# Three attention and recurrence layers with feed-forwards over 512 tokens

A Trainium2 kernel in Tile, and a series of changes to it. Each change is traced through the code, then its result is given.

The kernel keeps the activation as eight [128, 512] SBUF tiles `x` and runs three mixers, each followed by a feed-forward. `Stream` brings in weights as 128 by 128 tiles, TensorE projects into PSUM banks named by tag, and VectorE and ScalarE carry out norms, softmaxes and evacuations, with GpSimd taking part of the SBUF arithmetic. `ahead` and `boundary` compute projections early and leave their banks in `st.ready`, from which `proj` pops the oldest first. Score matrices of two heads go into `pairs`, a PSUM tile two banks wide that lives for the rest of the kernel. Tile orders conflicting accesses to a tile by the order of the code, and, once all buffers of a tag are taken, a tagged tile's first write waits until an earlier tile of the tag has been released.

## The inputs

The reference program's inputs, by name, type and shape:

~~~text
x: float32 [1, 512, 1024]
norm_mix_pre: float32 [1, 1024]
norm_mix_post: float32 [1, 1024]
norm_ffn_pre: float32 [1, 1024]
norm_ffn_post: float32 [1, 1024]
w_in: float32 [1, 1024, 2560]
rel_bias: float32 [32, 8]
sinks: float32 [1, 8]
rwkv_shift_mix: float32 [1, 1792]
w0: float32 [1, 512]
w_decay_up: float32 [1, 64, 512]
a0: float32 [1, 512]
w_iclr_up: float32 [1, 64, 512]
w_gate_up: float32 [1, 128, 512]
k_k: float32 [1, 512]
k_a: float32 [1, 512]
r_k: float32 [1, 8, 64]
ln_x_g: float32 [1, 512]
ln_x_b: float32 [1, 512]
w_out: float32 [1, 1024, 1024]
w_ffn_up: float32 [1, 1024, 8192]
conv_w: float32 [1, 3, 8192]
conv_b: float32 [1, 8192]
w_ffn_down: float32 [1, 4096, 1024]
positions_2: int32 [1, 512]
attn_norm_2: float32 [2, 1024]
ffn_norm_2: float32 [2, 1024]
final_norm_2: float32 [1024]
ev_w_in_2: float32 [1, 1024, 3080]
ev_fgate_b_2: float32 [1, 8]
ev_lambda_q1_2: float32 [1, 64]
ev_lambda_k1_2: float32 [1, 64]
ev_lambda_q2_2: float32 [1, 64]
ev_lambda_k2_2: float32 [1, 64]
ev_subln_2: float32 [1, 128]
ev_w_out_2: float32 [1, 1024, 1024]
od_w_in_2: float32 [1, 1024, 2516]
od_kv_norm_2: float32 [1, 128]
od_w_uk_2: float32 [1, 128, 8, 48]
od_w_uv_2: float32 [1, 128, 8, 64]
od_w_out_2: float32 [1, 1024, 1024]
ffn_w_in_2: float32 [2, 1024, 5632]
ffn_conv_w_2: float32 [2, 3, 5632]
ffn_conv_b_2: float32 [2, 5632]
ffn_w_out_2: float32 [2, 2816, 1024]
~~~

## The kernel

This version passes the check below. Parts that the changes do not touch are left out, as marked.

~~~python
import math
from contextlib import ExitStack, contextmanager
import numpy as np
import concourse.bass as bass
import concourse.tile as tile
from concourse import mybir
from concourse._compat import with_exitstack
F32 = mybir.dt.float32
F32R = mybir.dt.float32r
BF16 = mybir.dt.bfloat16
I32 = mybir.dt.int32
AF = mybir.ActivationFunctionType
OP = mybir.AluOpType
AX = mybir.AxisListType
PSUM = bass.MemoryType.PSUM
DRAM = bass.MemoryType.DRAM
CFG = {'order': 'D0 PK A0 D1 Q0 Q1 I0 A1 I1 J0 B0 Q2 S0 Q3 D2 A2 J1 I2 S1 B1 S2 J2 D3 s0 S3 A3 I3 r1 J3 s2 s1 B2 s3 B3 r0 r2 r3 F', 'inv': 'VVVV', 'rt': 'G', 'bt': 'G', 'bh': 'G', 'kh': 'G', 'kk': 'V', 't1': 'V', 'th': 'G', 'at': 'A', 'ti': 'A', 'sh': 'V', 'bb': 'bbbs', 'ob': 'onno', 'fa': 2, 'oa': 2, 'yc': [1, 1], 'xc': [1, 1], 'xa': ['GVGGGGVV', 'GVGGVGGV'], 'ev': 0, 'mb': 'qqb', 'fb': 'qqb', 'rc': 1, 'xm': [('ld', 'cs', 'th', 'dec')], 'xf': [('z', 'z', 'z', 'z')], 'mp': 'on', 'fp': 'os', 'rkv': 5, 'wo0': 0, 'wo1': 0, 'up': 0, 'wi': 0, 'spare': '', 'ahead': 'bno|a', 'hpi': 200, 'uact': 'A'}
P = 128
S = 512
D = 1024
NB = 4
HD = 64
NEG = -1e30
GONE = -3e38
KAPPA = math.exp(-0.5)
ROT = 16
INV_FREQ = np.array([1.0, 0.1939227432012558, 0.03760603070259094, 0.007292664609849453,
                     0.0014142135623842478, 0.00027424818836152554, 5.3182957344688475e-05,
                     1.0313385246263351e-05], np.float32)
TWO_PI_PARTS = (6.25, 0.033203125, -1.8e-05)
FFN1 = dict(nf=32, chunks=((0, 16), (16, 32)))
FFN2 = dict(nf=22, chunks=((0, 11), (11, 22)))
F1 = {"z": 4, "za": 2, "zu": 2, "u": 3, "gh": 16, "gl": 16, "acc": 8}
F2 = {"z": 4, "za": 2, "zu": 2, "u": 3, "gh": 13, "gl": 13, "acc": 8}
M2 = {"ot": 7, "cT": 4, "aq": 2, "ak": 2, "avt": 2, "p": 4, "pT": 3, "PT": 4, "on": 2, "pre": 2}
M3 = {"ot": 4, "pre": 2, "rtmp": 1, "isc": 3, "irl": 1, "selb": 3, "kf": 4, "vd": 4, "PT": 3,
      "sq": 1, "sk": 1, "svt": 2, "e": 3, "sg": 3, "cq": 4, "w3": 3}
GLOBAL = {"x": 8, "hh": 8, "hl": 8, "nsq": 2, "bc": 1}
BANKS = dict(q=2, b=1, n=1, a=1, o=1)
PAIRS = 1
PV = {}
def _pv_layout():
    at = 0
    for name, n in (("n_mix_pre", 8), ("n_mix_post", 8), ("n_ffn_pre", 8), ("n_ffn_post", 8), ("shift", 14),
                    ("w0", 4), ("a0", 4), ("k_k", 4), ("k_a", 4), ("r_k", 4), ("ln_g", 4), ("ln_b", 4),
                    ("attn_n0", 8), ("attn_n1", 8), ("ffn_n0", 8), ("ffn_n1", 8), ("final", 8),
                    ("subln", 1), ("kvn", 1), ("cw1", 256), ("cw2", 176), ("cw3", 176)):
        PV[name] = at
        at += n
    return at
NPV = _pv_layout()
class K:
    def __init__(self, tc, ctx, dbg):
        self.tc, self.nc, self.dbg = tc, tc.nc, dbg or {}
        self.c = ctx.enter_context(tc.tile_pool(name="cst", bufs=1))
        self.xp = ctx.enter_context(tc.tile_pool(name="xp", bufs=1))
        self.w = ctx.enter_context(tc.tile_pool(name="w", bufs=1))
        self.ps = ctx.enter_context(tc.tile_pool(name="ps", bufs=1, space=PSUM))
        self.dr = ctx.enter_context(tc.tile_pool(name="dr", bufs=1, space=DRAM))
        self.n = self.nq = self.nt = self.ns = 0
        self.pairs = None
        self.held = False
        self.spread = False
    @contextmanager
    def phase(self, name, bufs):
        with self.tc.tile_pool(name=name, bufs=1) as self.t:
            self.bufs = bufs
            yield
    def slot(self, name, shape=(P, S), dt=F32, tag=None):
        self.n += 1
        tag = tag or name
        if tag in GLOBAL:
            return self.xp.tile(list(shape), dt, name=f"{name}_{self.n}", tag=tag, bufs=GLOBAL[tag])
        return self.t.tile(list(shape), dt, name=f"{name}_{self.n}", tag=tag, bufs=self.bufs.get(tag, 1))
    def small(self, name, n, dt=F32):
        self.n += 1
        return self.t.tile([P, n], dt, name=f"{name}_{self.n}", tag="s_" + name, bufs=self.bufs.get("s_" + name, 2))
    def bank(self, tag):
        if tag == "s":
            return self.pss()
        if PAIRS == 2 and tag in "ab":
            return self.pairs[1][:, "ab".index(tag)]
        self.n += 1
        return self.ps.tile([P, S], F32, name=f"{tag}_{self.n}", tag=tag, bufs=BANKS[tag])
    def psq(self):
        self.nq += 1
        return self.bank("b" if self.spread and not self.held and self.nq % 3 == 0 else "q")
    def pss(self):
        self.ns += 1
        if self.pairs is None:
            return self.p1.tile([P, S], F32, name=f"s_{self.ns}", tag="s", bufs=2)
        return self.pairs[0][:, self.ns % 2]
    def pair(self):
        self.ns += 1
        return self.pairs[self.ns % PAIRS]
    def pstr(self, tag="tr"):
        if tag == "tr":
            self.nt += 1
            tag = "n" if self.held else "na"[self.nt % 2]
        return self.bank(tag)
    def pso(self):
        return self.bank("o")
    def const(self, name, ap, dt=F32):
        t = self.c.tile(list(ap.shape), ap.dtype, name=name)
        self.nc.sync.dma_start(t, ap)
        if dt != ap.dtype:
            u = self.c.tile(list(ap.shape), dt, name=name + "c")
# ... lines 108 to 110 left out
    def dump(self, name, ap):
        if name in self.dbg:
            self.nc.sync.dma_start(self.dbg[name], ap)
    def split(self, x, name):
        nc = self.nc
        hi, lo = self.slot(name + "h", dt=F32R), self.slot(name + "l", dt=F32R)
        nc.scalar.activation(hi, x, AF.Copy)
        nc.vector.tensor_tensor(lo, x, hi.bitcast(F32), op=OP.subtract)
        return hi, lo
# ... lines 120 to 130 left out
    def bcast_rows(self, y, ptag="tr"):
        q = self.pstr(ptag)
        for b in range(y.shape[1]):
            self.nc.tensor.transpose(q[:, b * P:(b + 1) * P], y[:, b:b + 1].to_broadcast([P, P]), self.ident)
        return q
# ... lines 136 to 148 left out
    def sums(self, ss, b0, heads):
        for b in range(heads[0].shape[1] // P):
            for i, sq in enumerate(heads):
                self.nc.tensor.matmul(ss[:, b0 + b:b0 + b + 1], sq[:, b * P:(b + 1) * P], self.ones[:, 0:1],
                                      start=(i == 0), stop=(i == len(heads) - 1))
    def inv_norm(self, ss, nb, n, eps, ptag="tr"):
        v = self.small("v", nb)
        self.nc.vector.tensor_scalar(v, ss[:, :nb], 1.0 / n, eps, op0=OP.mult, op1=OP.add)
        return self.bcast_rows(self.rsqrt(v, nb), ptag)
    def inv_rms(self, xs, eps, ptag="tr", chains=1, spare=None):
        ss = self.pstr(ptag)
        nb = xs[0].shape[1] // P
        self.sums(ss, 0, self.squares(xs, chains, spare))
        return self.inv_norm(ss, nb, len(xs) * P, eps, ptag)[:, :nb * P]
    def scaled_tiles(self):
        return [(self.slot("hh", dt=F32R), self.slot("hl", dt=F32R)) for _ in range(8)]
    def scale(self, x, t, gm, cols=(0, S)):
        nc = self.nc
        c0, c1 = cols
        hi, lo = (u[:, c0:c1] for u in t)
        nc.scalar.activation(hi, x[:, c0:c1], AF.Identity, scale=gm)
        nc.vector.scalar_tensor_tensor(lo, x[:, c0:c1], gm, hi.bitcast(F32), op0=OP.mult, op1=OP.subtract)
    def scaled(self, xs, g):
        out = self.scaled_tiles()
        for m, x in enumerate(xs):
            self.scale(x, out[m], self.pv[:, g + m:g + m + 1])
        return out
    def rstd(self, xs, ptag="tr", chains=1, spare=None):
        return self.keep(self.inv_rms(xs, 1e-6, ptag, chains, spare))
    def keep(self, q):
        bc = self.slot("bc")
        self.nc.scalar.activation(bc, q, AF.Copy)
        return bc
    def stream(self, ap):
        return Stream(self, ap)
    def dense(self, q, st, rhs):
        self.denses([q], [st], rhs)
# ... lines 186 to 197 left out
    def proj(self, st, rhs):
        if st.ready:
            return st.ready.pop(0)
        q = self.psq()
        self.dense(q, st, rhs)
        return q
    def ahead(self, st, rhs, n, banks=()):
        for q in [self.psq() for _ in range(n)] + [self.bank(b) for b in banks]:
            self.dense(q, st, rhs)
            st.ready.append(q)
    def to_rows(self, x, name, ptag="tr"):
# ... lines 209 to 214 left out
        return o
    def ffn(self, x, h, up, down, cw, nf, chunks, act, done, bc=None, parts=((0, S),), mid=None, before=None, after=None):
        nc = self.nc
        if bc is None:
# ... lines 219 to 264 left out
class Stream:
    def __init__(self, k, ap):
        self.pool = 0
        self.k, self.ap, self.i, self.cur, self.ready, self.raw, self.units = k, ap, 0, None, [], None, []
    def fetch(self):
        k = self.k
        k.n += 1
        raw = k.w.tile([P, 8, P], F32, name=f"raw_{k.n}", tag="raw", bufs=3)
        k.nc.sync.dma_start(raw, self.ap[self.i // 8 + len(self.units)])
        self.raw = raw
    def take(self):
        r = self.i % 8
        if r == 0:
            self.cur = self.units.pop(0) if self.units else self.unit()
        self.i += 1
        n = 8 // len(self.cur[0])
        return tuple(w[r // n][:, r % n] for w in self.cur)
    def prepare(self, slots):
        for tags in slots:
            self.units.append(self.unit(tags))
    def unit(self, tags=None):
# ... lines 286 to 291 left out
        else:
            hi = [k.w.tile([P, 8, P], F32R, name=f"wh_{k.n}", tag="wh", bufs=2)]
            lo = [k.w.tile([P, 8, P], F32R, name=f"wl_{k.n}", tag="wl", bufs=2)]
# ... lines 295 to 301 left out
HALVES = ((0, S // 2), (S // 2, S))
# ... lines 303 to 305 left out
    def apply():
        for m in range(8):
            yc, xc = y[m], x[m][:, cols[0]:cols[1]]
            nc.vector.scalar_tensor_tensor(yc, yc, k.pv[:, g + m:g + m + 1], bc, op0=OP.mult, op1=OP.mult)
            (nc.vector if CFG["xa"][i][m] == "V" else nc.gpsimd).tensor_tensor(xc, xc, yc, op=OP.add)
            k.scale(x[m], h[m], k.pv[:, g2 + m:g2 + m + 1], cols)
    return apply
def boundary(k, x, h, st, applies, banks, tags, post, more=None):
# ... lines 314 to 316 left out
    for i, cols in enumerate(HALVES):
# ... lines 318 to 320 left out
        if more:
            more(cols)
        heads.append(k.squares([t[:, c0:c1] for t in x], CFG["xc"][i], tags[i]))
    st.ready += qs
    ss = k.pstr()
    for i in range(2):
        k.sums(ss, 2 * i, heads[i])
    bc = k.keep(k.inv_norm(ss, 4, D, 1e-6))
    k.ahead(st, h, 0, post)
    return bc
M1 = {"u": 2, "rkv": 5, "bon": 2, "aab": 2, "vt": 2, "bht": 2, "kht": 2, "ar": 2, "RT": 1, "rq": 2, "rwo": 2,
      "sws": 2, "swp": 2, "swq": 4, "F": 2, "ST": 3, "s_hw0": 1, "s_om": 1, "s_ha0": 1, "s_hka": 1, "s_pc": 2}
def first_block(k, I, ctx):
    with k.phase("m1", dict(M1, rkv=CFG["rkv"])), k.tc.tile_pool(name="ps1", bufs=1, space=PSUM) as k.p1:
        x, h, up, bc = first_mixer(k, I)
    ps2 = ctx.enter_context(k.tc.tile_pool(name="ps2", bufs=1, space=PSUM))
    k.pairs = [ps2.tile([P, 2, S], F32, name=f"s{i}") for i in range(PAIRS)]
    for m in range(8):
        k.dump(f"x1_{m}", x[m])
    nc = k.nc
    k.c = ctx.enter_context(k.tc.tile_pool(name="cst2", bufs=1))
    with k.phase("f1", F1):
        y, applies, nxt, carry = [], [], [], []
        def done(m, q, acc, cols):
            nc.vector.tensor_tensor(acc, acc, q, op=OP.add)
            if cols == HALVES[0]:
                y.append([acc])
            else:
                y[m].append(acc)
        def mid():
            rope_tables(k, I, "z")
            carry.append(gate_weights(k, I))
        def before(i):
            if i == 1:
                nxt.append(k.stream(I["ev_w_in"]))
                nxt[1].pool = CFG["ev"]
                nxt[1].prepare(CFG["xf"])
        def after(i, cols):
            if i == 0:
                nxt.append(k.scaled_tiles())
            applies.append(post_add(k, x, [t[i] for t in y], PV["n_ffn_post"], 1e-6, cols, nxt[0], PV["attn_n0"], i))
        down = k.stream(I["w_ffn_down"])
        k.ffn(x, h, up, down, PV["cw1"], act=AF.Gelu_apprx_tanh, done=done, bc=bc, parts=HALVES, mid=mid, before=before, after=after, **FFN1)
        h, st = nxt
        q = k.pss()
        bc = boundary(k, x, h, st, applies, CFG["fb"], ("zu", "u"), CFG["fp"], lambda cols: gate_dense(k, q, carry[0], h, cols))
    for m in range(8):
        k.dump(f"x2_{m}", x[m])
    return x, h, st, bc, q
# ... lines 370 to 378 left out
def gate_dense(k, q, wz, h, cols):
    c0, c1 = cols
    for kk in range(8):
        for i in range(2):
            k.nc.tensor.matmul(q[:, c0:c1], wz[:, kk], h[kk][i][:, c0:c1], start=(kk == 0 and i == 0), stop=(kk == 7 and i == 1))
def load_x(k, I):
    x = []
    for m in range(8):
        t = k.slot("x")
        k.nc.sync.dma_start(t, I["x"][:, m])
        x.append(t)
    return x
def first_mixer(k, I):
    nc = k.nc
    pv = k.pv
    C = 64
    def pcol(name, i):
        return pv[:, PV[name] + i:PV[name] + i + 1]
# ... lines 397 to 426 left out
    nc.sync.dma_start(msk, I["c_rw"])
    oT, SW = {}, {}
    def swa_proj():
        SW["k"] = evac(k, k.proj(st, h), "swk", hbc)
        v = evac(k, k.proj(st, h), "u", hbc)
        SW["v"] = k.to_rows(v, "swv", "a")
    def swa_q(j):
        SW["q", j] = evac(k, k.proj(st, h), "swq", hbc, 0.125)
    def swa_table():
        oh, rb = k.slot("sws"), k.small("rb", 8)
        nc.gpsimd.dma_start(oh[:32, :384], I["c_onehot"])
        nc.gpsimd.dma_start(rb[:32], I["rel_bias"])
        q = k.pstr("a")
        nc.tensor.matmul(q[:8, :384], rb[:32, :8], oh[:32, :384], start=True, stop=True)
        wm = k.slot("sws")
        nc.gpsimd.dma_start(wm[:8, :384], I["c_win"])
        vec = k.slot("swp")
        nc.vector.tensor_tensor(vec[:8, :384], q[:8, :384], wm[:8, :384], op=OP.add)
        scr = k.dr.tile([8, 384], F32, name="relscr")
        nc.gpsimd.dma_start(scr, vec[:8, :384])
        J = k.slot("J", (P, P))
        nc.gpsimd.dma_start(J, I["c_rev"])
        sk = k.small("sink", 8)
        nc.gpsimd.dma_start(sk, I["sinks"].partition_broadcast(P))
        SW.update(sink=sk, J=J, scr=scr)
    def shifted(i, name):
        q = k.proj(st, h)
        u = k.slot("u")
        nc.vector.tensor_tensor(u, q, hbc, op=OP.mult)
        y = k.slot(name)
        nc.scalar.activation(y, u, AF.Identity, scale=om[:, i:i + 1])
        nc.vector.scalar_tensor_tensor(y[:, 1:], u[:, :S - 1], pcol("shift", i), y[:, 1:], op0=OP.mult, op1=OP.add)
        return y
    swa_table()
    z = shifted(12, "z")
    nc.scalar.activation(z[0:64], z[0:64], AF.Tanh)
    sg = shifted(13, "sg")
    nc.scalar.activation(sg, sg, AF.Tanh, scale=0.5)
    nc.vector.tensor_scalar(sg, sg, 0.5, 0.5, op0=OP.mult, op1=OP.add)
    R = {}
    def E(n, i=0):
        return dict(V=nc.vector, G=nc.gpsimd, A=nc.scalar)[CFG[n][i]]
    def chunks(t):
        return t.rearrange("p (c t) -> p c t", t=C)
    DP = {}
    def stage_d(j):
        DP[j] = shifted(j, "rkv"), shifted(4 + j, "rkv"), shifted(8 + j, "rkv")
    def stage_a(j):
# ... lines 475 to 551 left out
        X = [k.slot("x", (P, 4, 2, 64)) for _ in range(2)]
        q = k.pss()
        at = cs
        (nc.scalar.activation(chunks(at), at3, AF.Copy) if CFG["at"] == "A" else E("at").tensor_copy(chunks(at), at3))
        for b in range(NB):
            nc.tensor.transpose(q[:, b * P:(b + 1) * P], at[:, b * P:(b + 1) * P], k.ident)
        q2 = k.pss()
        for c in range(2):
            cs_ = slice(64 * c, 64 * c + 64)
            for u in range(8):
                nc.tensor.matmul(q2[cs_, u * 64:(u + 1) * 64], aak[cs_, u], vt[cs_, u * 64:(u + 1) * 64], start=True, stop=True)
        for i in range(2):
            nc.scalar.activation(X[i][:, :, 0], q[:, i * 256:(i + 1) * 256].rearrange("p (u d) -> p u d", d=64), AF.Copy)
            nc.scalar.activation(X[i][:, :, 1], q2[:, i * 256:(i + 1) * 256].rearrange("p (u d) -> p u d", d=64), AF.Copy)
        R[j] = dict(aab=aab, aq=aq, vt=vt, bht=bht, kht=kht, X=X, ar=ar, bon=bon, pc=pc)
    def inverse_rows(j):
        s2 = k.dr.tile([4, 32, 8, 32], F32, name=f"s2_{j}")
        M, T = k.slot("invm", (P, 32, 32)), k.slot("invt", (P, 8, 32))
        (nc.scalar.activation(T, tinit, AF.Copy) if CFG["ti"] == "A" else E("ti").tensor_copy(T, tinit))
        for g in range(4):
            i = g % 2
            nc.vector.transpose(out=M[32 * g:32 * g + 32], in_=R[j]["aab"][32 * g:32 * g + 32, :, 32 * i:32 * i + 32]
                                .rearrange("r u c -> r c u")[:, :, None, :].to_broadcast([32, 32, 4, 8]))
        tmp = k.slot("invp", (P, 256))
        for s in range(31):
            a, t = s // 4 + 1, 31 - s
            tv = tmp[:, :a * t].rearrange("p (a t) -> p a t", t=t)
            E("inv", j).tensor_tensor(tv, T[:, :a, s:s + 1].to_broadcast([P, a, t]),
                                    M[:, s + 1:, s:s + 1].rearrange("p t o -> p o t").to_broadcast([P, a, t]), op=OP.mult)
            E("inv", j).tensor_tensor(T[:, :a, s + 1:], T[:, :a, s + 1:], tv, op=OP.add)
        for g in range(4):
            nc.sync.dma_start(s2[g].rearrange("(i g) u c -> (g u) i c", g=4), T[32 * g:32 * g + 32])
        RT = k.slot("RT", (P, 8, P))
        nc.gpsimd.memset(RT, 0.0)
        for s4 in range(4):
            nc.sync.dma_start(RT[32 * s4:32 * s4 + 32, :, 32 * s4:32 * s4 + 32], s2[s4])
        R[j]["RT"] = RT
    def b_bank(j):
        return CFG["bb"][j]
    def o_bank(j):
        return CFG["ob"][j]
    def inverse_join(j):
# ... lines 594 to 604 left out
        Q = k.slot("rq", (P, 8, 32))
# ... lines 606 to 619 left out
    RW = {}
    F = [k.slot("F", (P, 4, P)) for _ in range(2)]
    for f in F:
        nc.gpsimd.memset(f, 0.0)
    def stage_b(j):
        r = R[j]
        aq, vt, bht, kht, ar = r["aq"], r["vt"], r["bht"], r["kht"], r["ar"]
        WU = r["X"]
# ... lines 628 to 702 left out
        nc.gpsimd.tensor_tensor(t, t, r["bon"], op=OP.add)
        q = k.pstr(b_bank(j))
        nc.tensor.matmul(q, gup[:, j * P:(j + 1) * P], sg, start=True, stop=True)
        nc.vector.tensor_tensor(t, t, q, op=OP.mult)
        k.dump(f"rw{j}", t)
        RW[j] = t
    def swa(j):
        kt, vt, qt = SW["k"], SW["v"], SW["q", j]
        rv = k.slot("sws", (P, 2, 256))
        for g in range(2):
            src = SW["scr"][j + 4 * g]
            nc.gpsimd.dma_start(rv[:, g], bass.AP(tensor=src.tensor, offset=src.offset, ap=[[1, P], [1, 256]]))
        q = k.pstr("a")
        nc.tensor.matmul(q, SW["J"], rv.rearrange("p g k -> p (g k)"), start=True, stop=True)
        bias = k.slot("swb", (P, 2, 256))
        nc.scalar.activation(bias, q.rearrange("p (g k) -> p g k", g=2), AF.Copy)
        sk = SW["sink"][:, j:j + 5:4]
        es, ls = k.small("es", 8), k.small("ls", 8)
        o = k.pso()
        def probs(b):
            k0 = max(b - 1, 0)
            nk = (b + 1 - k0) * P
            s = k.slot("sws", (P, 2, 256))
            for g in range(2):
                gs = slice(64 * g, 64 * g + 64)
                q = k.pstr("a")
                nc.tensor.matmul(q[:, :nk], qt[gs, b * P:(b + 1) * P], kt[gs, k0 * P:k0 * P + nk], start=True, stop=True)
                nc.vector.tensor_tensor(s[:, g, :nk], q[:, :nk], bias[:, g, 256 - nk:], op=OP.add)
            mx = k.small("mx", 2)
            nc.vector.tensor_reduce(mx, s[:, :, :nk], axis=AX.X, op=OP.max)
            nc.vector.tensor_tensor(mx, mx, sk, op=OP.max)
            nc.vector.tensor_scalar(mx, mx, -1.0, None, op0=OP.mult)
            nc.vector.tensor_tensor(es[:, 2 * b:2 * b + 2], mx, sk, op=OP.add)
            for g in range(2):
                i = 2 * b + g
                nc.scalar.activation(s[:, g, :nk], s[:, g, :nk], AF.Exp, bias=mx[:, g:g + 1], accum_out=ls[:, i:i + 1])
            return s
        def values(b, s):
            k0 = max(b - 1, 0)
            nn = b + 1 - k0
            nk = nn * P
            q = k.pstr("a")
            for g in range(2):
                for kb in range(nn):
                    nc.tensor.transpose(q[:, (g * nn + kb) * P:(g * nn + kb + 1) * P], s[:, g, kb * P:(kb + 1) * P], k.ident)
            pT = k.slot("swp")
            nc.scalar.activation(pT[:, :2 * nk], q[:, :2 * nk], AF.Copy)
            for g in range(2):
                for kb in range(nn):
                    nc.tensor.matmul(o[:, (2 * b + g) * 64:(2 * b + g + 1) * 64], pT[:, (g * nn + kb) * P:(g * nn + kb + 1) * P],
                                     vt[:, (k0 + kb) * P + 64 * g:(k0 + kb) * P + 64 * g + 64], start=(kb == 0), stop=(kb == nn - 1))
        prev = probs(0)
        for b in range(NB):
            cur = prev
            if b + 1 < NB:
                prev = probs(b + 1)
            values(b, cur)
        nc.scalar.activation(es, es, AF.Exp)
        nc.vector.tensor_tensor(ls, ls, es, op=OP.add)
        nc.vector.reciprocal(ls, ls)
        t = k.slot("swp", (P, 8, 64))
        nc.vector.tensor_tensor(t, o.rearrange("p (u d) -> p u d", d=64), ls[:, :, None].to_broadcast([P, 8, 64]), op=OP.mult)
        tf = t.rearrange("p u d -> p (u d)")
        q = k.pstr("a")
        for b in range(NB):
            nc.tensor.transpose(q[:, b * P:(b + 1) * P], tf[:, b * P:(b + 1) * P], k.ident)
        nc.scalar.activation(qt, q, AF.Copy)
    wo = k.stream(I["w_out"])
    y = []
    def out_first():
        rhs = [oT[j] for j in range(6)]
        for m in range(8):
            q = k.proj(wo, rhs)
            t = k.slot(("u", "u", "rkv", "rkv", "rkv", "rkv", "rkv", "kti")[m])
            nc.scalar.activation(t, q, AF.Copy)
            y.append(t)
# ... lines 779 to 808 left out
    return x, hn, up, boundary(k, x, hn, up, applies, CFG["mb"], ("sws", "swq"), CFG["mp"])
def finish_rows(k, o, scale=None, tag="h", on="on", ptag="tr"):
    nc = k.nc
    t = k.slot(on, (P, 8, 64))
# ... lines 813 to 822 left out
def rope_tables(k, I, tag):
    nc = k.nc
    k.caus = k.const("caus", I["c_caus"])
    k.causb = k.c.tile([P, P], BF16, name="causb")
    nc.vector.tensor_copy(k.causb, k.caus)
    k.tri = k.const("tri", I["c_tri"])
    k.strictb = k.c.tile([P, P], BF16, name="strictb")
    nc.vector.tensor_copy(k.strictb, k.const("strict", I["c_strict"]))
    pi, ang, n, t = (k.slot(name, dt=dt, tag=tag) for name, dt in (("pi", I32), ("ang", F32), ("nn", F32), ("rt", F32)))
    nc.sync.dma_start(pi, I["positions"].partition_broadcast(P))
    inv = k.const("invf", I["c_freq"])
    nc.vector.tensor_copy(ang, pi)
    nc.vector.tensor_scalar(ang, ang, inv[:, 0:1], None, op0=OP.mult)
    nc.vector.tensor_scalar(n, ang, 1.0 / (2 * math.pi), 12582912.0, op0=OP.mult, op1=OP.add)
    nc.vector.tensor_scalar(n, n, 12582912.0, None, op0=OP.subtract)
    for c in _two_pi():
        nc.vector.scalar_tensor_tensor(ang, n, -c, ang, op0=OP.mult, op1=OP.add)
    nc.vector.tensor_scalar(ang, ang, math.pi, -math.pi, op0=OP.min, op1=OP.max)
    k.cos, k.sin = k.c.tile([P, S], F32, name="cosT"), k.c.tile([P, S], F32, name="sinT")
    nc.scalar.activation(k.sin, ang, AF.Sin, scale=inv[:, 1:2])
    nc.scalar.activation(t, ang, AF.Abs)
    half = k.c.tile([P, 1], F32, name="halfpi")
    nc.gpsimd.memset(half, math.pi / 2)
    nc.scalar.activation(k.cos, t, AF.Sin, scale=-1.0, bias=half)
    k.rot = k.const("rot", I["c_rot"])
    filler(k, 1472)
def _two_pi():
# ... lines 850 to 856 left out
    return parts
def rope(k, q, name, bc, scale=None):
    nc = k.nc
    x = evac(k, q, "pre", bc, scale)
# ... lines 861 to 866 left out
    return u
def evac(k, q, name, bc, scale=None):
    t = k.slot(name)
    if scale is None:
        k.nc.vector.tensor_tensor(t, q, bc, op=OP.mult)
    else:
        k.nc.vector.scalar_tensor_tensor(t, q, scale, bc, op0=OP.mult, op1=OP.mult)
    return t
def plain(k, q, name):
    t = k.slot(name)
    k.nc.scalar.activation(t, q, AF.Copy)
    return t
def scores(k, qq, qt, kt, b, alone=False):
    n = (b + 1) * P
    for hh in range(2):
        hs = slice(64 * hh, 64 * hh + 64)
        k.nc.tensor.matmul(qq[:, hh, :n], qt[hs, b * P:(b + 1) * P], kt[hs, :n], start=True, stop=alone)
def masks(k, qq, mask, at, n):
    for hh in range(2):
        k.nc.tensor.matmul(qq[:, hh, at:n], k.identb, mask, start=False, stop=True)
def rows_T(k, p, b, i, tag="pT"):
# ... lines 888 to 897 left out
    return t
def put_T(k, p, b, i, pt):
    nc = k.nc
    q = k.pstr()
    for kb in range(b + 1):
        nc.tensor.transpose(q[:, kb * P:(kb + 1) * P], p[:, kb * P:(kb + 1) * P], k.ident)
    dst, src = pt[:, b:4 * b + 1:3], q[:, :(b + 1) * P].rearrange("p (c t) -> p c t", t=P)
    if i % 2:
        nc.vector.tensor_copy(dst, src)
    else:
        nc.scalar.activation(dst, src, AF.Copy)
def values(k, pts, v):
    o = k.pso()
    for kb in range(NB):
        for hh in range(2):
            k.nc.tensor.matmul(o[64 * hh:64 * hh + 64, kb * P:], v(kb, hh), pts[hh][:, 4 * kb:3 * kb + NB].rearrange("p c t -> p (c t)"), start=(kb == 0),
                               stop=(kb == NB - 1), skip_group_check=True)
    return o
# ... lines 916 to 937 left out
def even_layer(k, I, x, h, st, bc, q):
# ... lines 939 to 987 left out
    CL, CR = [], []
    for g in range(2):
# ... lines 990 to 997 left out
        for src, dst in ((L, CL), (Rr, CR)):
# ... lines 999 to 1003 left out
            dst.append(t)
    def fox_qk(j):
        qt = evac(k, k.proj(st, h), "aq", bc, 0.125)
        return qt, evac(k, k.proj(st, h), "ak", bc)
    def fox_proj(j, qk=None):
        qt, kt = qk or fox_qk(j)
        vt = k.to_rows(evac(k, k.proj(st, h), "av", bc), "avt")
        return qt, kt, vt
    def fox(j, qt, kt, vt):
        ls8 = k.small("ls8", 8)
        pts = [k.slot("PT", (P, 13, P)) for _ in range(2)]
        for b in range(NB):
            n = (b + 1) * P
            qq = k.pair()
            scores(k, qq, qt, kt, b)
            for hh in range(2):
                g, i = divmod(2 * j + hh, 4)
                nc.tensor.matmul(qq[:, hh, :n], CL[g][32 * i:32 * i + 32, b * P:(b + 1) * P], CR[g][32 * i:32 * i + 32, :n],
                                 start=False, stop=False, tile_position=(32 * i, 0))
            masks(k, qq, k.causb, b * P, n)
            nm = k.small("nm", 2)
            nc.vector.tensor_reduce(nm, qq[:, :, :n], axis=AX.X, op=OP.max, negate=True)
            for hh in range(2):
                u = 2 * b + hh
                p = k.slot("p")
                nc.scalar.activation(p[:, :n], qq[:, hh, :n], AF.Exp, bias=nm[:, hh:hh + 1], accum_out=ls8[:, u:u + 1])
                put_T(k, p, b, u, pts[hh])
        o = values(k, pts, lambda kb, hh: vt[:, kb * P + 64 * hh:kb * P + 64 * hh + 64])
        oT[j] = divided(k, o, ls8, "ot")
# ... lines 1033 to 1043 left out
    def diff_proj(j):
        qt = rope(k, k.proj(st, h), "aq", bc, 0.125)
        kt = rope(k, k.proj(st, h), "ak", bc)
        vt = k.to_rows(evac(k, k.proj(st, h), "av", bc), "avt")
        return qt, kt, vt
    def diff(j, qt, kt, vt):
        ls1 = k.small("ls1", 4)
        o = k.pso()
        for b in range(NB):
            n = (b + 1) * P
            ps, l12 = [], k.small("l12", 2)
            qq = k.pair()
            scores(k, qq, qt, kt, b)
            masks(k, qq, k.causb, b * P, n)
            nm = k.small("nm", 2)
            nc.vector.tensor_reduce(nm, qq[:, :, :n], axis=AX.X, op=OP.max, negate=True)
            for hh in range(2):
                p = k.slot("p")
                nc.scalar.activation(p[:, :n], qq[:, hh, :n], AF.Exp, bias=nm[:, hh:hh + 1],
                                     accum_out=(ls1[:, b:b + 1] if hh == 0 else l12[:, 1:2]))
                ps.append(p)
            nc.vector.reciprocal(l12[:, 0:1], l12[:, 1:2])
            nc.vector.tensor_tensor(l12[:, 0:1], l12[:, 0:1], ls1[:, b:b + 1], op=OP.mult)
            nc.vector.tensor_tensor(l12[:, 0:1], l12[:, 0:1], lam, op=OP.mult)
            nc.vector.scalar_tensor_tensor(ps[0][:, :n], ps[1][:, :n], l12[:, 0:1], ps[0][:, :n], op0=OP.mult, op1=OP.add)
            pT = rows_T(k, ps[0], b, b)
            for kb in range(b + 1):
                nc.tensor.matmul(o[:, b * P:(b + 1) * P], pT[:, kb * P:(kb + 1) * P], vt[:, kb * P:(kb + 1) * P],
                                 start=(kb == 0), stop=(kb == b))
        rl = k.small("rl", 4)
        nc.vector.reciprocal(rl, ls1)
        t = k.slot("on", (P, NB, P))
        nc.vector.tensor_tensor(t, o.rearrange("p (b d) -> p b d", d=P), rl[:, :, None].to_broadcast([P, NB, P]), op=OP.mult)
        sq, va = k.slot("osq", (P, NB, P)), k.small("va", 4)
        for b in range(NB):
            nc.scalar.activation(sq[:, b], t[:, b], AF.Square, accum_out=va[:, b:b + 1])
        nc.vector.tensor_scalar(va, va, 1.0 / P, 1e-6, op0=OP.mult, op1=OP.add)
        y = k.rsqrt(va, 4)
        nc.vector.tensor_tensor(t, t, y[:, :, None].to_broadcast([P, NB, P]), op=OP.mult)
        q = k.pstr()
        for b in range(NB):
            nc.tensor.transpose(q[:, b * P:(b + 1) * P], t[:, b], k.ident)
        if j < 3:
            oT[4 + j] = k.slot("ot")
            nc.scalar.activation(oT[4 + j], q, AF.Identity, scale=sub)
        else:
            hi, lo = k.slot("hh", dt=F32R), k.slot("hl", dt=F32R)
            nc.scalar.activation(hi, q, AF.Identity, scale=sub)
            nc.vector.scalar_tensor_tensor(lo, q, sub, hi.bitcast(F32), op0=OP.mult, op1=OP.subtract)
            oT[4 + j] = hi, lo
    cur = fox_proj(0)
    qk = fox_qk(1)
    fox(0, *cur)
    for j in range(1, 4):
        cur = fox_proj(j, qk)
        qk = None
        fox(j, *cur)
    for j in range(4):
        cur = diff_proj(j)
        if j == 3:
            for i in range(7):
                oT[i] = k.split(oT[i], "h")
        diff(j, *cur)
    project_out(k, I["ev_w_out"], x, oT, (range(4), range(4, 8)), "x3")
def pv1(k, name, i=0):
    return k.pv[:, PV[name] + i:PV[name] + i + 1]
def odd_layer(k, I, x):
    nc = k.nc
    h = k.scaled(x, PV["attn_n1"])
    st = k.stream(I["od_w_in"])
    k.ahead(st, h, CFG["oa"])
    bc = k.rstd(x)
    oT = {}
    t0 = rope(k, k.proj(st, h), "t0", bc)
    ikd = k.slot("kf")
    nc.scalar.activation(ikd[0:64], t0[0:64], AF.Copy)
    nc.scalar.activation(ikd[64:128], t0[0:64], AF.Copy)
    q = k.pstr()
    for b in range(NB):
        nc.tensor.transpose(q[:, b * P:(b + 1) * P], t0[:, b * P:(b + 1) * P], k.ident)
    iw = k.small("iw", 16)
    nc.scalar.activation(iw.rearrange("p (b i) -> p b i", i=4), q.rearrange("p (b c) -> p b c", c=P)[:, :, 80:84], AF.Copy, scale=0.5)
    iq = [rope(k, k.proj(st, h), "kf", bc) for _ in range(2)]
    sel = {}
    for b in range(1, NB):
        n = (b + 1) * P
        sc = k.slot("isc")
        for i in range(4):
            if i % 2 == 0:
                qq, rl = k.pair(), k.slot("irl", (P, 2, S))
                scores(k, qq, iq[i // 2], ikd, b, True)
                nc.scalar.activation(rl[:, :, :n], qq[:, :, :n], AF.Relu)
            r, w = rl[:, i % 2, :n], iw[:, 4 * b + i:4 * b + i + 1]
            if i == 0:
                nc.vector.tensor_scalar(sc[:, :n], r, w, None, op0=OP.mult)
            else:
                nc.vector.scalar_tensor_tensor(sc[:, :n], r, w, sc[:, :n], op0=OP.mult, op1=OP.add)
        nc.vector.tensor_tensor(sc[:, b * P:n], sc[:, b * P:n], k.caus, op=OP.add)
        sel[b] = sc
    ckv = evac(k, k.proj(st, h), "ckv", bc)
    nb = k.inv_rms([ckv], 1e-6)
    nc.vector.scalar_tensor_tensor(ckv, ckv, pv1(k, "kvn"), nb, op0=OP.mult, op1=OP.mult)
    wuk, wuv, skr = k.slot("w3", (P, 4, P)), k.slot("w3"), k.slot("w3", (P, P))
    nc.sync.dma_start(wuk, I["w_uk"])
    nc.sync.dma_start(wuv, I["w_uv"])
    nc.sync.dma_start(skr, I["c_kr"])
    kfull = []
    for j in range(4):
        q = k.pstr()
        nc.tensor.matmul(q, wuk[:, j], ckv, start=True, stop=False)
        nc.tensor.matmul(q, skr, t0, start=False, stop=True)
        kfull.append(plain(k, q, "kf"))
    vd = []
# ... lines 1157 to 1160 left out
    def topk(b):
# ... lines 1162 to 1164 left out
        for r in range(16):
            m8 = k.small("m8", 8)
            nc.vector.max(out=m8, in_=sc[:, :n])
            nc.vector.match_replace(out=sc[:, :n], in_to_replace=m8, in_values=sc[:, :n], imm_value=GONE)
        sb = k.slot("selb", (P, S), BF16)
        nc.vector.tensor_scalar(sb[:, :n], sc[:, :n], GONE, NEG, op0=OP.not_equal, op1=OP.mult)
        sel[b] = sb
    def sb_proj(j):
        qt = evac(k, k.proj(st, h), "sq", bc, 0.125)
        kt = evac(k, k.proj(st, h), "sk", bc)
        vt = k.to_rows(evac(k, k.proj(st, h), "sv", bc), "svt")
        return qt, kt, vt
    def stick(j, qt, kt, vt):
        pts = [k.slot("PT", (P, 13, P)) for _ in range(2)]
        for b in range(NB):
            n = (b + 1) * P
            qq = k.pair()
            scores(k, qq, qt, kt, b)
            masks(k, qq, k.strictb, b * P, n)
            a, r = k.slot("e", (P, 2, S)), k.slot("sg", (P, 2, S))
            nc.scalar.activation(a[:, :, :n], qq[:, :, :n], AF.Sigmoid)
            nc.scalar.activation(r[:, :, :n], qq[:, :, :n], AF.Sigmoid, scale=-1.0)
            for hh in range(2):
                back = r[:, hh, n - 1:0:-1]
                nc.vector.tensor_tensor_scan(back, back, back, 1.0, op0=OP.mult, op1=OP.min)
                nc.gpsimd.tensor_tensor(a[:, hh, :n - 1], a[:, hh, :n - 1], r[:, hh, 1:n], op=OP.mult)
                put_T(k, a[:, hh], b, 2 * b + hh, pts[hh])
        o = values(k, pts, lambda kb, hh: vt[:, kb * P + 64 * hh:kb * P + 64 * hh + 64])
        oT[4 + j] = plain(k, o, "ot")
    def dsa_proj(j):
        return rope(k, k.proj(st, h), "cq", bc, 0.125)
    def dsa(j, qt):
        kt = kfull[j]
        ls8 = k.small("ls8", 8)
        pts = [k.slot("PT", (P, 13, P)) for _ in range(2)]
        for b in range(NB):
            n = (b + 1) * P
            qq = k.pair()
            scores(k, qq, qt, kt, b)
            masks(k, qq, sel[b][:, :n] if b else k.causb, 0, n)
            nm = k.small("nm", 2)
            nc.vector.tensor_reduce(nm, qq[:, :, :n], axis=AX.X, op=OP.max, negate=True)
            p = k.slot("e", (P, 2, S))
            for hh in range(2):
                u = 2 * b + hh
                nc.scalar.activation(p[:, hh, :n], qq[:, hh, :n], AF.Exp, bias=nm[:, hh:hh + 1], accum_out=ls8[:, u:u + 1])
                put_T(k, p[:, hh], b, u, pts[hh])
        o = values(k, pts, lambda kb, hh: vd[kb][:, (2 * j + hh) * 64:(2 * j + hh + 1) * 64])
        oT[j] = divided(k, o, ls8, "on")
    for j in range(4):
        if j:
            topk(j)
        cur = sb_proj(j)
        stick(j, *cur)
    cq = [dsa_proj(j) for j in range(4)]
    for j in range(4):
        oT[4 + j] = k.split(oT[4 + j], "h")
    for j in range(4):
        dsa(j, cq[j])
        oT[j] = k.split(oT[j], "h")
    project_out(k, I["od_w_out"], x, oT, (range(4, 8), range(4)), "x5")
def ffn2(k, I, x, layer, out=None):
    nc = k.nc
    def done(m, q, acc, cols):
        xc = x[m][:, cols[0]:cols[1]]
        nc.gpsimd.tensor_tensor(xc, xc, acc, op=OP.add)
        nc.vector.tensor_tensor(xc, xc, q, op=OP.add)
        if cols[1] == S:
            k.dump(f"x{4 + 2 * layer}_{m}", x[m])
    applies = []
    def after(i, cols):
        c0, c1 = cols
        bc = k.inv_rms([t[:, c0:c1] for t in x], 1e-6)
        def apply():
            for m in range(8):
                t = x[m][:, c0:c1]
                nc.vector.scalar_tensor_tensor(t, t, pv1(k, "final", m), bc, op0=OP.mult, op1=OP.mult)
                nc.sync.dma_start(out[:, m, c0:c1], t)
        applies.append(apply)
    k.ffn(x, k.scaled(x, PV[f"ffn_n{layer}"]), k.stream(I[f"ffn_up{layer}"]), k.stream(I[f"ffn_down{layer}"]), PV[f"cw{2 + layer}"], act=AF.Silu,
          done=done, parts=HALVES if out is not None else ((0, S),), after=after if out is not None else None, **FFN2)
    for f in applies:
        f()
def filler(k, size):
    k.n += 1
    t = k.c.tile([P, size // 4], F32, name=f"filler_{k.n}")
    k.nc.gpsimd.memset(t[:, 0:1], 0.0)
@with_exitstack
def net(ctx, tc, I, out, dbg=None, stages=(1, 2, 3)):
# ... lines 1254 to 1256 left out
    k.pv = k.c.tile([P, NPV], F32, name="pv")
    nc.sync.dma_start(k.pv[:, :PV["cw1"]], I["pv"][:, :PV["cw1"]])
    k.ones = k.c.tile([P, P], F32, name="ones")
    nc.gpsimd.memset(k.ones, 1.0)
    k.identb = k.c.tile([P, P], BF16, name="identb")
    nc.vector.tensor_copy(k.identb, k.ident)
    filler(k, 1824)
    if 1 in stages:
        x, h, st, bc, q = first_block(k, I, ctx)
    else:
        x, h, st, bc, q = load_x(k, I), None, None, None, None
        nc.sync.dma_start(k.pv[:, PV["cw1"]:], I["pv"][:, PV["cw1"]:])
        k.spread = True
        k.c = ctx.enter_context(tc.tile_pool(name="cst2", bufs=1))
        with k.phase("rope", {"z": 4}):
            rope_tables(k, I, "z")
    if 2 in stages:
        with k.phase("m2", M2):
            even_layer(k, I, x, h, st, bc, q)
        with k.phase("f2", F2):
            ffn2(k, I, x, 0)
    if 3 in stages:
        with k.phase("m3", M3):
            odd_layer(k, I, x)
        with k.phase("f3", F2):
            ffn2(k, I, x, 1, out)
    else:
        with k.phase("end", {"y": 3}):
            for m in range(8):
                nc.sync.dma_start(out[:, m], x[m])
def _units(w, cols, rows=None):
    w = np.asarray(w)
    kt = w.shape[0] // P
    parts = []
    for c in cols:
        blk = w[:, c] if len(c) == P else np.concatenate([w[:, c], np.zeros((w.shape[0], P - len(c)), w.dtype)], 1)
        parts.append(blk.reshape(kt, P, P))
    return _pack(np.concatenate(parts))
def _pack(tiles):
    n = len(tiles)
    return np.ascontiguousarray(tiles.reshape(n // 8, 8, P, P).transpose(0, 2, 1, 3))
def _down(w, chunks):
    w = np.asarray(w)
    t = w.reshape(w.shape[0] // P, P, 8, P).transpose(2, 0, 1, 3)
    return _pack(np.concatenate([t[:, a:b].reshape(-1, P, P) for a, b in chunks]))
# ... lines 1302 to 1404 left out
def kernel(**inputs):
# ... lines 1406 to 1409 left out
    I = {n: nc.dram_tensor(f"in_{n}", v.shape, mybir.dt.from_np(v.dtype), kind="ExternalInput").ap()
         for n, v in arrays.items()}
    out = nc.dram_tensor("out", (P, 8, S), F32, kind="ExternalOutput").ap()
# ... lines 1413 to 1418 left out
~~~

## The check

Each version is built for the chip and then run in the instruction-level simulator with its race detector on. The run must end, and the outputs must be finite and agree with the reference within bounds. A version can fail by a data race (a PSUM bank conflict among them), a semaphore race, a deadlock, NaN or inf, wrong values, a read of memory that it has not written, or a refusal by the build. The simulator fills memory that was never written with NaN and refuses most reads of bytes that still belong to an earlier tile. Tile gives a tile its slot at its first write; tiles of one tag take their slots in the order in which the code first writes them, while other ready work may be reordered; a deadlock over slots is found when the kernel is built.

## Change 1, to the kernel above

~~~diff
--- before.py
+++ after.py
@@ -14,7 +14,7 @@
 AX = mybir.AxisListType
 PSUM = bass.MemoryType.PSUM
 DRAM = bass.MemoryType.DRAM
-CFG = {'order': 'D0 PK A0 D1 Q0 Q1 I0 A1 I1 J0 B0 Q2 S0 Q3 D2 A2 J1 I2 S1 B1 S2 J2 D3 s0 S3 A3 I3 r1 J3 s2 s1 B2 s3 B3 r0 r2 r3 F', 'inv': 'VVVV', 'rt': 'G', 'bt': 'G', 'bh': 'G', 'kh': 'G', 'kk': 'V', 't1': 'V', 'th': 'G', 'at': 'A', 'ti': 'A', 'sh': 'V', 'bb': 'bbbs', 'ob': 'onno', 'fa': 2, 'oa': 2, 'yc': [1, 1], 'xc': [1, 1], 'xa': ['GVGGGGVV', 'GVGGVGGV'], 'ev': 0, 'mb': 'qqb', 'fb': 'qqb', 'rc': 1, 'xm': [('ld', 'cs', 'th', 'dec')], 'xf': [('z', 'z', 'z', 'z')], 'mp': 'on', 'fp': 'os', 'rkv': 5, 'wo0': 0, 'wo1': 0, 'up': 0, 'wi': 0, 'spare': '', 'ahead': 'bno|a', 'hpi': 200, 'uact': 'A'}
+CFG = {'order': 'D0 PK A0 D1 Q0 Q1 I0 A1 I1 J0 B0 Q2 S0 Q3 D2 A2 J1 I2 S1 B1 S2 J2 D3 s0 S3 A3 I3 r1 J3 s2 s1 B2 s3 B3 r0 r2 r3 F', 'inv': 'VVVV', 'rt': 'G', 'bt': 'G', 'bh': 'G', 'kh': 'G', 'kk': 'V', 't1': 'V', 'th': 'G', 'at': 'A', 'ti': 'A', 'sh': 'V', 'bb': 'bbbs', 'ob': 'onno', 'fa': 2, 'oa': 2, 'yc': [1, 1], 'xc': [1, 1], 'xa': ['GVGGGGVV', 'GVGGVGGV'], 'ev': 0, 'mb': 'qqb', 'fb': 'qqb', 'rc': 1, 'xm': [('ld', 'cs', 'th', 'dec')], 'xf': [('z', 'z', 'z', 'z')], 'mp': 'os', 'fp': 'os', 'rkv': 5, 'wo0': 0, 'wo1': 0, 'up': 0, 'wi': 0, 'spare': '', 'ahead': 'bno|a', 'hpi': 200, 'uact': 'A'}
 P = 128
 S = 512
 D = 1024
~~~

The change sets `mp` to `os`, so the `boundary` call that ends `first_mixer` computes its last projection ahead into an `s` bank instead of bank `n`. Two things are to be checked: whether the `p1` tile left in `up.ready` is read before `ps2`'s `pairs` take its bank, and whether an `s` buffer is free when `boundary` writes that tile.

`boundary` receives `mp` as `post` and ends with `k.ahead(st, h, 0, post)`, which writes one projection into bank `o` and one into `bank("s")`. There `pss` finds `self.pairs is None`, so the second is a tile of `ps1`. `first_block` passes `up` to `k.ffn(...)` after the `with` has closed. Tile schedules when its context ends and makes each release depend on all accessors, so that later read still holds the bank. PSUM has 8 banks (the Trainium skill, "PSUM — Partial Sum Buffer"); `BANKS` takes 6, so `pairs[0]` needs the two `s` banks. It gets them at its first write, and the first printed use, `q = k.pss()`, stands behind the `k.ffn` call. That write waits for the release, while the read needs nothing from `pairs`.

Tag `s` has `bufs=2`. In `stage_a`, `q` and `q2` are read by the copies into `X`; the `s` bank of `b_bank(3)` is read by the multiply into `t`. These readers stand before `boundary` and depend on nothing it writes, so a buffer comes free and no circle forms.

Verdict: it passes the check.

Result: the version passed the check.

## Change 2, to the kernel above

~~~diff
--- before.py
+++ after.py
@@ -448,7 +448,9 @@
         nc.gpsimd.dma_start(J, I["c_rev"])
         sk = k.small("sink", 8)
         nc.gpsimd.dma_start(sk, I["sinks"].partition_broadcast(P))
-        SW.update(sink=sk, J=J, scr=scr)
+        nsk = k.small("nsink", 8)
+        nc.vector.tensor_scalar(nsk, sk, -1.0, None, op0=OP.mult)
+        SW.update(sink=sk, nsink=nsk, J=J, scr=scr)
     def shifted(i, name):
         q = k.proj(st, h)
         u = k.slot("u")
@@ -568,10 +570,10 @@
         s2 = k.dr.tile([4, 32, 8, 32], F32, name=f"s2_{j}")
         M, T = k.slot("invm", (P, 32, 32)), k.slot("invt", (P, 8, 32))
         (nc.scalar.activation(T, tinit, AF.Copy) if CFG["ti"] == "A" else E("ti").tensor_copy(T, tinit))
-        for g in range(4):
-            i = g % 2
-            nc.vector.transpose(out=M[32 * g:32 * g + 32], in_=R[j]["aab"][32 * g:32 * g + 32, :, 32 * i:32 * i + 32]
-                                .rearrange("r u c -> r c u")[:, :, None, :].to_broadcast([32, 32, 4, 8]))
+        ab = R[j]["aab"]
+        for o in (32, 96):
+            nc.scalar.activation(ab[o:o + 32, :, 0:32], ab[o:o + 32, :, 32:64], AF.Copy)
+        nc.vector.transpose(out=M, in_=ab[:, :, 0:32].rearrange("r u c -> r c u")[:, :, None, :].to_broadcast([P, 32, 4, 8]))
         tmp = k.slot("invp", (P, 256))
         for s in range(31):
             a, t = s // 4 + 1, 31 - s
@@ -716,7 +718,7 @@
         nc.tensor.matmul(q, SW["J"], rv.rearrange("p g k -> p (g k)"), start=True, stop=True)
         bias = k.slot("swb", (P, 2, 256))
         nc.scalar.activation(bias, q.rearrange("p (g k) -> p g k", g=2), AF.Copy)
-        sk = SW["sink"][:, j:j + 5:4]
+        sk, nk_ = SW["sink"][:, j:j + 5:4], SW["nsink"][:, j:j + 5:4]
         es, ls = k.small("es", 8), k.small("ls", 8)
         o = k.pso()
         def probs(b):
@@ -728,11 +730,9 @@
                 q = k.pstr("a")
                 nc.tensor.matmul(q[:, :nk], qt[gs, b * P:(b + 1) * P], kt[gs, k0 * P:k0 * P + nk], start=True, stop=True)
                 nc.vector.tensor_tensor(s[:, g, :nk], q[:, :nk], bias[:, g, 256 - nk:], op=OP.add)
-            mx = k.small("mx", 2)
-            nc.vector.tensor_reduce(mx, s[:, :, :nk], axis=AX.X, op=OP.max)
-            nc.vector.tensor_tensor(mx, mx, sk, op=OP.max)
-            nc.vector.tensor_scalar(mx, mx, -1.0, None, op0=OP.mult)
-            nc.vector.tensor_tensor(es[:, 2 * b:2 * b + 2], mx, sk, op=OP.add)
+            mx = es[:, 2 * b:2 * b + 2]
+            nc.vector.tensor_reduce(mx, s[:, :, :nk], axis=AX.X, op=OP.max, negate=True)
+            nc.vector.tensor_tensor(mx, mx, nk_, op=OP.min)
             for g in range(2):
                 i = 2 * b + g
                 nc.scalar.activation(s[:, g, :nk], s[:, g, :nk], AF.Exp, bias=mx[:, g:g + 1], accum_out=ls[:, i:i + 1])
@@ -757,6 +757,8 @@
             if b + 1 < NB:
                 prev = probs(b + 1)
             values(b, cur)
+        nc.vector.tensor_tensor(es.rearrange("p (b g) -> p b g", g=2), es.rearrange("p (b g) -> p b g", g=2),
+                                sk[:, None, :].to_broadcast([P, NB, 2]), op=OP.add)
         nc.scalar.activation(es, es, AF.Exp)
         nc.vector.tensor_tensor(ls, ls, es, op=OP.add)
         nc.vector.reciprocal(ls, ls)
@@ -1052,14 +1054,15 @@
         for b in range(NB):
             n = (b + 1) * P
             ps, l12 = [], k.small("l12", 2)
-            qq = k.pair()
-            scores(k, qq, qt, kt, b)
-            masks(k, qq, k.causb, b * P, n)
-            nm = k.small("nm", 2)
-            nc.vector.tensor_reduce(nm, qq[:, :, :n], axis=AX.X, op=OP.max, negate=True)
             for hh in range(2):
+                hs = slice(64 * hh, 64 * hh + 64)
+                q = k.pss()
+                nc.tensor.matmul(q[:, :n], qt[hs, b * P:(b + 1) * P], kt[hs, :n], start=True, stop=False)
+                nc.tensor.matmul(q[:, b * P:n], k.identb, k.causb, start=False, stop=True)
+                nm = k.small("nm", 1)
+                nc.vector.tensor_reduce(nm, q[:, :n], axis=AX.X, op=OP.max, negate=True)
                 p = k.slot("p")
-                nc.scalar.activation(p[:, :n], qq[:, hh, :n], AF.Exp, bias=nm[:, hh:hh + 1],
+                nc.scalar.activation(p[:, :n], q[:, :n], AF.Exp, bias=nm,
                                      accum_out=(ls1[:, b:b + 1] if hh == 0 else l12[:, 1:2]))
                 ps.append(p)
             nc.vector.reciprocal(l12[:, 0:1], l12[:, 1:2])
@@ -1091,12 +1094,9 @@
             nc.scalar.activation(hi, q, AF.Identity, scale=sub)
             nc.vector.scalar_tensor_tensor(lo, q, sub, hi.bitcast(F32), op0=OP.mult, op1=OP.subtract)
             oT[4 + j] = hi, lo
-    cur = fox_proj(0)
-    qk = fox_qk(1)
-    fox(0, *cur)
-    for j in range(1, 4):
-        cur = fox_proj(j, qk)
-        qk = None
+    prev = None
+    for j in range(4):
+        cur = fox_proj(j)
         fox(j, *cur)
     for j in range(4):
         cur = diff_proj(j)
~~~

The change uses one full-height transpose in `inverse_rows`, keeps the negated maximum of `swa` in `es`, splits `diff`'s scores per head, and calls `fox_proj(j)` just before each `fox`. Two things are to be checked: whether no later reader needs the `aab` blocks that the new copies overwrite, and whether every bank left in `st.ready` is read before `fox(0)` writes that bank.

ScalarE copies `ab[o:o + 32, :, 32:64]` into columns 0:32 for `o` 32 and 96, the blocks that `g` 1 and 3 used to read. VectorE transposes in 32 by 32 blocks (the Trainium skill, "VectorE: DVE Perf Modes"), so the full-height call fills the same `M`, and Tile orders it behind the copies. `stage_b` unpacks `aq, vt, bht, kht, ar`, not `aab`; most of `inverse_join` is left out, so its reads of `aab` cannot be traced here. What decides is the second place.

`boundary` gets `qqb`, does `st.ready += qs`, and `ahead` then appends `o` and `s`. The `s` bank is a half of `pairs[0]`. `fox_proj(0)` calls `k.proj` three times and takes `q`, `q`, `b`; the removed `fox_qk(1)` took `o` and `s` before `fox(0)`.

Now `fox(0)` comes first. With `PAIRS = 1`, each `k.pair()` returns `pairs[0]`, and `scores` writes both halves with `start=True`; at `b` 3, `n` is 512, the whole half. The tile is permanent, so no slot wait protects the old value. `fox_proj(1)` then reads masked scores of `fox(0)` as its `ak` projection, and head pair 1 attends with wrong keys.

Verdict: it gives wrong values.

Result: the version gave wrong values.

~~~text
output 0 (1, 512, 1024): relative error 5.652e-01 (under 2e-2 is asked for); farthest at (0, 500, 97): -8.813837051391602 for -0.11698015034198761
~~~

## Change 3, on top of change 1

This one passes the check and is taken as given; later changes start from it.

~~~diff
--- before.py
+++ after.py
@@ -36,8 +36,8 @@
 M3 = {"ot": 4, "pre": 2, "rtmp": 1, "isc": 3, "irl": 1, "selb": 3, "kf": 4, "vd": 4, "PT": 3,
       "sq": 1, "sk": 1, "svt": 2, "e": 3, "sg": 3, "cq": 4, "w3": 3}
 GLOBAL = {"x": 8, "hh": 8, "hl": 8, "nsq": 2, "bc": 1}
-BANKS = dict(q=2, b=1, n=1, a=1, o=1)
-PAIRS = 1
+BANKS = dict(q=2, n=1, o=1)
+PAIRS = 2
 PV = {}
 def _pv_layout():
     at = 0
@@ -58,7 +58,7 @@
         self.ps = ctx.enter_context(tc.tile_pool(name="ps", bufs=1, space=PSUM))
         self.dr = ctx.enter_context(tc.tile_pool(name="dr", bufs=1, space=DRAM))
         self.n = self.nq = self.nt = self.ns = 0
-        self.pairs = None
+        self.pairs = [self.ps.tile([P, 2, S], F32, name=f"s{i}") for i in range(PAIRS)]
         self.held = False
         self.spread = False
     @contextmanager
@@ -87,8 +87,6 @@
         return self.bank("b" if self.spread and not self.held and self.nq % 3 == 0 else "q")
     def pss(self):
         self.ns += 1
-        if self.pairs is None:
-            return self.p1.tile([P, S], F32, name=f"s_{self.ns}", tag="s", bufs=2)
         return self.pairs[0][:, self.ns % 2]
     def pair(self):
         self.ns += 1
@@ -331,10 +329,8 @@
 M1 = {"u": 2, "rkv": 5, "bon": 2, "aab": 2, "vt": 2, "bht": 2, "kht": 2, "ar": 2, "RT": 1, "rq": 2, "rwo": 2,
       "sws": 2, "swp": 2, "swq": 4, "F": 2, "ST": 3, "s_hw0": 1, "s_om": 1, "s_ha0": 1, "s_hka": 1, "s_pc": 2}
 def first_block(k, I, ctx):
-    with k.phase("m1", dict(M1, rkv=CFG["rkv"])), k.tc.tile_pool(name="ps1", bufs=1, space=PSUM) as k.p1:
+    with k.phase("m1", dict(M1, rkv=CFG["rkv"])):
         x, h, up, bc = first_mixer(k, I)
-    ps2 = ctx.enter_context(k.tc.tile_pool(name="ps2", bufs=1, space=PSUM))
-    k.pairs = [ps2.tile([P, 2, S], F32, name=f"s{i}") for i in range(PAIRS)]
     for m in range(8):
         k.dump(f"x1_{m}", x[m])
     nc = k.nc
@@ -436,7 +432,7 @@
         oh, rb = k.slot("sws"), k.small("rb", 8)
         nc.gpsimd.dma_start(oh[:32, :384], I["c_onehot"])
         nc.gpsimd.dma_start(rb[:32], I["rel_bias"])
-        q = k.pstr("a")
+        q = k.pss()
         nc.tensor.matmul(q[:8, :384], rb[:32, :8], oh[:32, :384], start=True, stop=True)
         wm = k.slot("sws")
         nc.gpsimd.dma_start(wm[:8, :384], I["c_win"])
~~~

## Change 4, on top of change 3

~~~diff
--- before.py
+++ after.py
@@ -1268,12 +1268,16 @@
             rope_tables(k, I, "z")
     if 2 in stages:
         with k.phase("m2", M2):
+            k.held = True
             even_layer(k, I, x, h, st, bc, q)
+            k.held = False
         with k.phase("f2", F2):
             ffn2(k, I, x, 0)
     if 3 in stages:
         with k.phase("m3", M3):
+            k.held = True
             odd_layer(k, I, x)
+            k.held = False
         with k.phase("f3", F2):
             ffn2(k, I, x, 1, out)
     else:
~~~

The change sets `k.held` around `even_layer` and `odd_layer`, so that there a default `pstr` uses only bank `n` and `psq` only bank `q`. Two things are to be checked: whether neither layer needs two default `pstr` results live at once, and whether the values that `boundary` left in `st.ready` in halves of `pairs` are read before `k.pair()` hands those halves out.

With `held` set, every default `pstr` is a tile of tag `n`, with one buffer. `put_T` transposes into its `q` and copies it into `pts` at once. In `inv_rms`, `ss` is read into `v` by `inv_norm`, and the transposes of `bcast_rows` read what `rsqrt` made from `v`, so the second tile's data already needs the first one's read. `nb` in `odd_layer` is read by the update of `ckv` before the `kfull` loop calls `pstr`. At the end of `diff`, the evacuations of `q` close its use. Each next tile waits only for reads that do not need it, so one bank serves. Tag `q` has two buffers, as many as `k.ahead(st, h, CFG["oa"])` takes, and `proj` pops both before the next `psq`.

`boundary` gets `qqb`, adds its `qs`, and `ahead` appends `o` and `s`. Bank `b` is `pairs[1][:, 1]` and `s` is a half of `pairs[0]`. `fox_proj(0)` pops `q`, `q`, `b`, and `fox_qk(1)` pops `o`, `s`; each `evac` reads its bank into SBUF. Both calls stand before `fox(0, *cur)`, whose `k.pair()` is the first printed call after `boundary` to hand out those halves, so Tile orders the score matmuls behind the reads.

Verdict: it passes the check.

Result: the version passed the check.

## Change 5, on top of change 3

~~~diff
--- before.py
+++ after.py
@@ -34,7 +34,7 @@
 F2 = {"z": 4, "za": 2, "zu": 2, "u": 3, "gh": 13, "gl": 13, "acc": 8}
 M2 = {"ot": 7, "cT": 4, "aq": 2, "ak": 2, "avt": 2, "p": 4, "pT": 3, "PT": 4, "on": 2, "pre": 2}
 M3 = {"ot": 4, "pre": 2, "rtmp": 1, "isc": 3, "irl": 1, "selb": 3, "kf": 4, "vd": 4, "PT": 3,
-      "sq": 1, "sk": 1, "svt": 2, "e": 3, "sg": 3, "cq": 4, "w3": 3}
+      "sq": 1, "sk": 1, "svt": 2, "e": 3, "sg": 2, "sc": 2, "cq": 4, "w3": 3}
 GLOBAL = {"x": 8, "hh": 8, "hl": 8, "nsq": 2, "bc": 1}
 BANKS = dict(q=2, n=1, o=1)
 PAIRS = 2
@@ -1268,12 +1268,16 @@
             rope_tables(k, I, "z")
     if 2 in stages:
         with k.phase("m2", M2):
+            k.held = True
             even_layer(k, I, x, h, st, bc, q)
+            k.held = False
         with k.phase("f2", F2):
             ffn2(k, I, x, 0)
     if 3 in stages:
         with k.phase("m3", M3):
+            k.held = True
             odd_layer(k, I, x)
+            k.held = False
         with k.phase("f3", F2):
             ffn2(k, I, x, 1, out)
     else:
~~~

The change sets `k.held` around `even_layer` and `odd_layer`, lowers `sg` in `M3` from three buffers to two, and adds an entry `sc`. Two things are to be checked: whether two `sg` buffers suffice for every tile of that tag live at once in `odd_layer`, and whether bank `n` alone can serve each default `pstr` call of both layers.

`stick` takes one `k.slot("sg", (P, 2, S))` per `b` as `r`, 4096 bytes per partition. ScalarE writes it with `scale=-1.0`, the scan rewrites it in place, and GpSimd's multiply by `r[:, hh, 1:n]` for `hh` 1 is its last reader; `put_T` reads `a`, not `r`. With two buffers, the tile for `b + 2` waits for the multiply of `b`, which needs nothing from later blocks. So two suffice, and the tag shrinks by 4096 bytes. The entry `sc` is only a count that `self.bufs.get(tag, 1)` looks up when a slot of that tag is asked for; the indexer's variable `sc` has tag `isc`.

With `held` set, a default `pstr` always takes tag `n`, one buffer. In `fox`, `stick` and `dsa`, `put_T` fills `q` and copies it to `pts` before its next call. The `q` behind `iw` is read before the `iq` projections, and each `q` of the `kfull` loop is evacuated by `plain` within its pass. In `inv_norm`, `v` reads `ss` before `bcast_rows` has data to transpose. Each new tile waits on reads that are independent of it.

Verdict: it passes the check.

Result: the version passed the check.
